# Transformer encoder layer with pooling, differential attention, gates and feed-forward

A Trainium2 kernel in Tile, and a series of changes to it. Each change is traced through the code, then its result is given.

The kernel works in two phases, and every large product except the attention scores, which take two, is three matmuls over high and low F32R parts that accumulate in one PSUM bank. Phase one normalises and transposes `x` into `hT`, runs eight heads as a pipeline of generators stepped in `ORDER`, and then computes the pooling and gate projections; its results go to `y_dram`, `p_dram` and `g_dram`. Phase two merges the gated branches into `mT`, adds the output projection to `x` in `y`, normalises into `h2T`, and runs the feed-forward layer in chunks that add into `y`. TensorE does matmuls and transposes, ScalarE the table functions and most high parts, VectorE and GpSimd most other arithmetic. Tile orders the engines, and tiles share slots by tag: 27 of 4 KiB in "U", eight in "W", two in "raw", and in phase two seven in "U2", four in "W2" and eight banks in "b".

## The reference

~~~python
import math
import jax, jax.numpy as jnp
from jax import lax
import numpy as np
D_MODEL = 1024
BATCH = 1
SEQ = 1024
DEPTH = 1
CHUNK = 64
Q_BLOCK = 128
POOL_WINDOWS = (2, 4, 8, 16)
N_POOL_GROUPS = len(POOL_WINDOWS)
POOL_GROUP_DIM = D_MODEL // 8
POOL_DIM = N_POOL_GROUPS * POOL_GROUP_DIM
N_HEADS = 8
HEAD_DIM = D_MODEL // 16
V_HEAD_DIM = 2 * HEAD_DIM
QK_DIM = N_HEADS * 2 * HEAD_DIM
V_DIM = N_HEADS * V_HEAD_DIM
IN_DIM = POOL_DIM + 2 * QK_DIM + V_DIM
D_FF = 4 * D_MODEL
N_BRANCHES = 2
EPS = 1e-6
kernel_name = "hybrid_pool_diffattn_gated_encoder"
def rmsnorm(x, g):
    xf = x.astype(jnp.float32)
    y = xf * lax.rsqrt(jnp.mean(xf * xf, axis=-1, keepdims=True) + EPS)
    return (y * g.astype(jnp.float32)).astype(x.dtype)
def head_rmsnorm(x, g):
    xf = x.astype(jnp.float32)
    return xf * lax.rsqrt(jnp.mean(xf * xf, axis=-1, keepdims=True) + EPS) * g.astype(jnp.float32)
def alibi_slopes(n):
    return jnp.asarray(np.array([2.0 ** (-8.0 * (i + 1) / n) for i in range(n)], dtype=np.float32))
def pool_mixer(u, w_grp, scale):
    B, S, _ = u.shape
    uf = u.astype(jnp.float32).reshape(B, S, N_POOL_GROUPS, POOL_GROUP_DIM)
    csum = jnp.pad(jnp.cumsum(uf, axis=1), ((0, 0), (1, 0), (0, 0), (0, 0)))
    t = jnp.arange(S)
    pooled = []
    for g, w in enumerate(POOL_WINDOWS):
        lo = jnp.maximum(t + 1 - w, 0)
        win_sum = csum[:, 1:, g] - csum[:, lo, g]
        cnt = (t + 1 - lo).astype(jnp.float32)
        pooled.append(win_sum / cnt[None, :, None])
    mixed = jnp.stack(pooled, axis=2) - uf
    y = jnp.einsum('bsgc,gcd->bsgd', mixed, w_grp.astype(jnp.float32))
    return (y.reshape(B, S, POOL_DIM) * scale.astype(jnp.float32)).astype(u.dtype)
def diff_attention(q, k, v, g_q, g_k, lam, g_sub, lambda_init):
    B, S = q.shape[0], q.shape[1]
    qn = head_rmsnorm(q, g_q) * (HEAD_DIM ** -0.5)
    kn = head_rmsnorm(k, g_k)
    vf = v.astype(jnp.float32)
    lam = lam.astype(jnp.float32)
    slopes = alibi_slopes(N_HEADS)
    pos = jnp.arange(S)
    key_chunk = pos // CHUNK
    nb = S // Q_BLOCK
    q_blocks = qn.reshape(B, nb, Q_BLOCK, N_HEADS, 2, HEAD_DIM).transpose(1, 0, 2, 3, 4, 5)
    q_pos = pos.reshape(nb, Q_BLOCK)
    neg = jnp.finfo(jnp.float32).min
    def block(args):
        qblk, qp = args
        s = jnp.einsum('bqhid,bkhid->bihqk', qblk, kn)
        dist = jnp.abs(qp[:, None] - pos[None, :]).astype(jnp.float32)
        bias = -slopes[:, None, None] * dist
        allowed = key_chunk[None, :] <= (qp // CHUNK)[:, None]
        s = jnp.where(allowed, s + bias, neg)
        p = jax.nn.softmax(s, axis=-1)
        a = p[:, 0] - lam * p[:, 1]
        return jnp.einsum('bhqk,bkhe->bqhe', a, vf)
    o = lax.map(block, (q_blocks, q_pos))
    o = o.transpose(1, 0, 2, 3, 4).reshape(B, S, N_HEADS, V_HEAD_DIM)
    o = head_rmsnorm(o, g_sub) * (1.0 - lambda_init)
    return o.reshape(B, S, V_DIM).astype(v.dtype)
def setup_inputs(seed: int = 0) -> dict:
    key = jax.random.key(seed)
    ks = jax.random.split(key, 20)
    f32 = jnp.float32
    def nrm(k, shape, fan_in):
        return jax.random.normal(k, shape, f32) * (fan_in ** -0.5)
    def gain(k, shape):
        return 1.0 + 0.05 * jax.random.normal(k, shape, f32)
    return {
        "x": jax.random.normal(ks[0], (BATCH, SEQ, D_MODEL), f32),
        "g_mix": gain(ks[1], (DEPTH, D_MODEL)),
        "w_in": nrm(ks[2], (DEPTH, D_MODEL, IN_DIM), D_MODEL),
        "w_pool_grp": nrm(ks[3], (DEPTH, N_POOL_GROUPS, POOL_GROUP_DIM, POOL_GROUP_DIM), POOL_GROUP_DIM),
        "pool_scale": gain(ks[4], (DEPTH, POOL_DIM)),
        "g_q": gain(ks[5], (DEPTH, HEAD_DIM)),
        "g_k": gain(ks[6], (DEPTH, HEAD_DIM)),
        "lambda_qk": 0.1 * jax.random.normal(ks[7], (DEPTH, 4, HEAD_DIM), f32),
        "g_sub": gain(ks[8], (DEPTH, V_HEAD_DIM)),
        "w_branch_pool": nrm(ks[9], (DEPTH, POOL_DIM, D_MODEL), POOL_DIM),
        "w_branch_attn": nrm(ks[10], (DEPTH, V_DIM, D_MODEL), V_DIM),
        "w_gate": nrm(ks[11], (DEPTH, D_MODEL, N_BRANCHES * D_MODEL), D_MODEL),
        "b_gate": 0.01 * jax.random.normal(ks[12], (DEPTH, N_BRANCHES * D_MODEL), f32),
        "w_out": nrm(ks[13], (DEPTH, D_MODEL, D_MODEL), D_MODEL),
        "g_ffn": gain(ks[14], (DEPTH, D_MODEL)),
        "w_up": nrm(ks[15], (DEPTH, D_MODEL, D_FF), D_MODEL),
        "w_down": nrm(ks[16], (DEPTH, D_FF, D_MODEL), D_FF),
    }
def reference(x, g_mix, w_in, w_pool_grp, pool_scale, g_q, g_k, lambda_qk, g_sub,
              w_branch_pool, w_branch_attn, w_gate, b_gate, w_out, g_ffn, w_up, w_down):
    B, S, _ = x.shape
    for l in range(DEPTH):
        lambda_init = 0.8 - 0.6 * math.exp(-0.3 * l)
        h = rmsnorm(x, g_mix[l])
        z = h @ w_in[l]
        u_pool = z[..., :POOL_DIM]
        q = z[..., POOL_DIM:POOL_DIM + QK_DIM].reshape(B, S, N_HEADS, 2, HEAD_DIM)
        k = z[..., POOL_DIM + QK_DIM:POOL_DIM + 2 * QK_DIM].reshape(B, S, N_HEADS, 2, HEAD_DIM)
        v = z[..., POOL_DIM + 2 * QK_DIM:].reshape(B, S, N_HEADS, V_HEAD_DIM)
        y_pool = pool_mixer(u_pool, w_pool_grp[l], pool_scale[l])
        lq = lambda_qk[l].astype(jnp.float32)
        lam = jnp.exp(jnp.sum(lq[0] * lq[1])) - jnp.exp(jnp.sum(lq[2] * lq[3])) + lambda_init
        y_attn = diff_attention(q, k, v, g_q[l], g_k[l], lam, g_sub[l], lambda_init)
        gates = jax.nn.sigmoid(h @ w_gate[l] + b_gate[l])
        merged = (gates[..., :D_MODEL] * (y_pool @ w_branch_pool[l])
                  + gates[..., D_MODEL:] * (y_attn @ w_branch_attn[l]))
        x = x + merged @ w_out[l]
        h2 = rmsnorm(x, g_ffn[l])
        x = x + jnp.square(jax.nn.relu(h2 @ w_up[l])) @ w_down[l]
    return x
_drawn_inputs = setup_inputs
def setup_inputs(seed=0):
    import zlib
    import numpy as np
    out = dict(_drawn_inputs(seed))
    spreads = {}
    factors = {'pool_scale': 2.671, 'g_q': 2.828, 'g_k': 2.782, 'g_sub': 2.739, 'b_gate': 8.0}
    for name, (base, spread) in spreads.items():
        noise = np.random.default_rng([zlib.crc32(name.encode()), seed]).standard_normal(out[name].shape)
        drawn = base * np.exp(spread * noise) if base else spread * noise
        out[name] = __import__('jax').numpy.asarray(drawn.astype(out[name].dtype))
    for name, factor in factors.items():
        out[name] = (out[name] * factor).astype(out[name].dtype)
    return out
~~~

## The kernel

This version passes the check below.

~~~python
from contextlib import ExitStack
import concourse.bass as bass
import concourse.tile as tile
from concourse import mybir
from concourse.masks import make_identity
from concourse._compat import with_exitstack
F32 = mybir.dt.float32
F32R = mybir.dt.float32r
I32 = mybir.dt.int32
AF = mybir.ActivationFunctionType
ALU = mybir.AluOpType
AX = mybir.AxisListType
PSUM = bass.MemoryType.PSUM
DRAM = bass.MemoryType.DRAM
P = 128
S = 1024
D = 1024
NT = S // P
NK = D // P
H = 8
HD = 64
POOLD = 512
WINDOWS = (2, 4, 8, 16)
EPS = 1e-6
MASKED = -1.0e30
BIG = 3.0e38
LAMBDA_INIT = 0.2
N_U = 27
N_W = 8
N_RAW = 2
N_U2 = 7
N_W2 = 4
N_SX = 2
N_Q = 2
N_S1 = 8
P2ONLY = 0
N_Z = 2
N_S = 2
N_T = 2
N_F = 1
N_FW = 4
N_FR = 3
N_FO = 3
O = "B1 I6 X-2 C2 H5 D2 G6 E3 F4 W-2 A0"
ORDER = [(w[0], int(w[1:])) for w in O.split()]
@with_exitstack
def encoder_kernel(
    ctx: ExitStack,
    tc: tile.TileContext,
    x: bass.AP,
    g_mix: bass.AP,
    w_in: bass.AP,
    w_pool_grp: bass.AP,
    pool_scale: bass.AP,
    g_q: bass.AP,
    g_k: bass.AP,
    lambda_qk: bass.AP,
    g_sub: bass.AP,
    w_branch_pool: bass.AP,
    w_branch_attn: bass.AP,
    w_gate: bass.AP,
    b_gate: bass.AP,
    w_out: bass.AP,
    g_ffn: bass.AP,
    w_up: bass.AP,
    w_down: bass.AP,
    out: bass.AP,
):
    nc = tc.nc
    x, out = x[0], out[0]
    w_in, w_gate, w_out = w_in[0], w_gate[0], w_out[0]
    w_branch_pool, w_branch_attn = w_branch_pool[0], w_branch_attn[0]
    w_up, w_down, w_pool_grp = w_up[0], w_down[0], w_pool_grp[0]
    const = ctx.enter_context(tc.tile_pool(name="const", bufs=1))
    upool = ctx.enter_context(tc.tile_pool(name="upool", bufs=N_U))
    wpool = ctx.enter_context(tc.tile_pool(name="wpool", bufs=N_W))
    rpool = ctx.enter_context(tc.tile_pool(name="rpool", bufs=N_RAW))
    dram = ctx.enter_context(tc.tile_pool(name="dram", bufs=1, space=DRAM))
    def ut(shape, dt, name):
        return upool.tile(shape, dt, tag="U", name=name)
    def wt(shape, name):
        return wpool.tile(shape, F32R, tag="W", name=name)
    def raw(shape, name):
        return rpool.tile(shape, F32, tag="raw", name=name)
    def f(ap):
        return ap.bitcast(F32)
    def split(hi, lo, src, lo_eng=None):
        nc.scalar.copy(hi, src)
        (lo_eng or nc.vector).tensor_tensor(lo, src, f(hi), op=ALU.subtract)
    def mm3(ps, lhs_hi, lhs_lo, rhs_hi, rhs_lo, first, last):
        nc.tensor.matmul(ps, lhs_hi, rhs_hi, start=first, stop=False)
        nc.tensor.matmul(ps, lhs_hi, rhs_lo, start=False, stop=False)
        nc.tensor.matmul(ps, lhs_lo, rhs_hi, start=False, stop=last)
    identf = const.tile([P, P], F32, name="identf")
    make_identity(nc, identf)
    identr = const.tile([P, P], F32R, name="identr")
    nc.vector.tensor_copy(identr, identf)
    mhalf = const.tile([P, 4], F32, name="mhalf")
    nc.gpsimd.memset(mhalf, -0.5)
    ones = const.tile([P, P], F32R, name="ones")
    nc.gpsimd.memset(f(ones), 1.0)
    onecol = const.tile([P, 1], F32, name="onecol")
    nc.gpsimd.memset(onecol, 1.0)
    inv = const.tile([P, 16], F32, name="inv")
    for i in range(16):
        nc.gpsimd.memset(inv[:, i : i + 1], 1.0 / (i + 1))
    cols = const.tile([P, 32], F32, name="cols")
    gs = const.tile([P, 1], F32, name="gs")
    y_dram = dram.tile([D, S], F32, name="y_dram")
    p_dram = dram.tile([POOLD, S], F32, name="p_dram")
    g_dram = dram.tile([2 * D, S], F32, name="g_dram")
    def rsq(dst, ss, n, c):
        nc.vector.tensor_scalar(dst, ss, c, EPS, op0=ALU.mult, op1=ALU.add)
        nc.gpsimd.tensor_tensor(dst, dst, mhalf[:, :n], op=ALU.pow)
    def norm_transpose(xt, gb, t, dst, small, trp, trtag):
        th, c0 = t // 4, (t % 4) * P
        hn = ut([P, D], F32, f"hn{t}")
        ss = small.tile([P, 1], F32, tag="ss", name=f"ss{t}", bufs=2)
        rs = small.tile([P, 1], F32, tag="rs", name=f"rs{t}", bufs=2)
        nc.scalar.activation(hn, xt, AF.Square, accum_out=ss)
        rsq(rs, ss, 1, 1.0 / D)
        nc.vector.scalar_tensor_tensor(hn, xt, rs, gb, op0=ALU.mult, op1=ALU.mult)
        for j in range(2):
            ps = trp.tile([P, 512], F32, tag=trtag, name=f"hps{t}_{j}")
            for i in range(4):
                k = 4 * j + i
                nc.tensor.transpose(ps[:, i * P : (i + 1) * P], hn[:, k * P : (k + 1) * P], identf)
            for i in range(2):
                kp = 2 * j + i
                src = ps[:, i * 256 : (i + 1) * 256].rearrange("p (a b) -> p a b", a=2)
                split(dst[kp, th, 0][:, :, c0 : c0 + P], dst[kp, th, 1][:, :, c0 : c0 + P], src)
    def alloc_T(prefix, th, n2=0):
        return {
            (kp, th, hl): (u2 if 2 * kp + hl < n2 else ut)([P, 2, 512], F32R, f"{prefix}{kp}_{th}_{hl}")
            for kp in range(NK // 2)
            for hl in range(2)
        }
    with ExitStack() as ph:
        sp = ph.enter_context(tc.tile_pool(name="sp", bufs=1))
        ps_z = ph.enter_context(tc.tile_pool(name="ps_z", bufs=N_Z, space=PSUM))
        ps_s = ph.enter_context(tc.tile_pool(name="ps_s", bufs=N_S, space=PSUM))
        ps_o = ph.enter_context(tc.tile_pool(name="ps_o", bufs=1, space=PSUM))
        ps_t = ph.enter_context(tc.tile_pool(name="ps_t", bufs=N_T, space=PSUM))
        ps_f = ph.enter_context(tc.tile_pool(name="ps_f", bufs=N_F, space=PSUM))
        fp = ph.enter_context(tc.tile_pool(name="fp", bufs=1))
        def s1(shape, dt, name):
            return sp.tile(shape, dt, tag="s1", name=name, bufs=N_S1)
        xs = {}
        def load_x(t):
            xs[t] = ut([P, D], F32, f"x{t}")
            nc.sync.dma_start(xs[t], x[t * P : (t + 1) * P, :])
        w_qkv = w_in[:, POOLD:].rearrange("(kk p) (s c) -> p kk s c", p=P, s=3)
        Wh = {}
        raws = {}
        def load_w(h, kp):
            rw = raw([P, 2, 384], f"rqkv{h}_{kp}")
            for i in range(2):
                nc.sync.dma_start(
                    rw[:, i, :].rearrange("p (s c) -> p s c", s=3),
                    w_qkv[:, 2 * kp + i, :, h * P : (h + 1) * P],
                )
            raws[h, kp] = rw
        load_x(0)
        gmb = ut([P, D], F32, "gmb")
        load_w(0, 0)
        nc.scalar.dma_start(gmb, g_mix[0].partition_broadcast(P))
        load_w(0, 1)
        for t in range(1, 4):
            load_x(t)
            if t < 3:
                load_w(0, t + 1)
        for t in range(4, NT):
            load_x(t)
        hT = {}
        rows = sp.tile([32, P], F32, name="rows")
        nc.gpsimd.memset(rows, 0.0)
        nc.sync.dma_start(rows[0:16, :], b_gate[0].rearrange("(r p) -> r p", p=P))
        nc.sync.dma_start(rows[16:20, :], pool_scale[0].rearrange("(r p) -> r p", p=P))
        nc.sync.dma_start(rows[20:21, :], g_sub)
        gqk = sp.tile([P, 2, HD], F32, name="gqk")
        nc.scalar.dma_start(gqk[:, 0, :], g_q[0].partition_broadcast(P))
        nc.scalar.dma_start(gqk[:, 1, :], g_k[0].partition_broadcast(P))
        lqk = s1([P, 4, HD], F32, "lqk")
        nc.scalar.dma_start(lqk, lambda_qk[0].partition_broadcast(P))
        dneg = sp.tile([P, S], F32, name="dneg")
        di = ut([P, S], I32, "di")
        nc.gpsimd.iota(di, pattern=[[-1, S]], base=S - P, channel_multiplier=1)
        nc.vector.tensor_copy(dneg, di)
        nc.vector.scalar_tensor_tensor(dneg, dneg, -1.0, dneg, op0=ALU.mult, op1=ALU.min)
        nc.gpsimd.memset(dneg[0:64, S - 64 : S], MASKED)
        def norm_x(t):
            if t % 4 == 0:
                hT.update(alloc_T("hT", t // 4))
            norm_transpose(xs.pop(t), gmb, t, hT, sp, ps_t, "tr")
        def split_w(h, kp, eng):
            rw = raws.pop((h, kp))
            for i in range(2):
                w = wt([P, 2, 384], f"wqkv{h}_{2 * kp + i}")
                split(w[:, 0, :], w[:, 1, :], rw[:, i, :], eng)
                Wh.setdefault(h, []).append(w)
        def small_params():
            cols_ps = ps_t.tile([P, 512], F32, tag="tr", name="cols_ps")
            nc.tensor.transpose(cols_ps[:, 0:32], rows, identf[0:32, 0:32])
            nc.vector.tensor_copy(cols, cols_ps[:, 0:32])
            nc.vector.tensor_scalar(gs, cols[:, 20:21], 1.0 - LAMBDA_INIT, None, op0=ALU.mult)
            nc.vector.scalar_tensor_tensor(
                gg, gqk[:, 0, :], HD ** -0.5, gqk[:, 1, :], op0=ALU.mult, op1=ALU.mult
            )
            nc.vector.tensor_tensor(lp, lqk[:, 0:4:2, :], lqk[:, 1:4:2, :], op=ALU.mult)
            nc.vector.tensor_reduce(ls, lp, axis=AX.X, op=ALU.add)
            nc.scalar.activation(ls, ls, AF.Exp)
            nc.vector.scalar_tensor_tensor(
                nlam, ls[:, 1:2], -LAMBDA_INIT, ls[:, 0:1], op0=ALU.add, op1=ALU.subtract
            )
        gg = sp.tile([P, HD], F32, name="gg")
        lp = sp.tile([P, 2, HD], F32, name="lp")
        ls = sp.tile([P, 2], F32, name="ls")
        nlam = sp.tile([P, 1], F32, name="nlam")
        KV = {}
        st = {}
        ATs = {}
        rzs = {}
        def head_start(h):
            ggh = sp.tile([P, HD], F32, tag="ggh", name=f"ggh{h}", bufs=2)
            nc.gpsimd.tensor_scalar(ggh, gg, 2.0 ** (h + 1), None, op0=ALU.mult)
            K = [ut([P, 2, 512], F32R, f"K{h}_{i}") for i in range(2)]
            V = [ut([P, 4, 2, P], F32R, f"V{h}_{i}") for i in range(2)]
            KV[h] = (K, V, ggh)
        def stage_qkv(h, t):
            th, c0 = t // 4, (t % 4) * P
            z = ps_z.tile([P, 512], F32, tag="z", name=f"z{h}_{t}")
            st[h, t] = {"z": z}
            for k in range(NK):
                l_hi = hT[k // 2, th, 0][:, k % 2, c0 : c0 + P]
                l_lo = hT[k // 2, th, 1][:, k % 2, c0 : c0 + P]
                w = Wh[h][k]
                mm3(z[:, 0:384], l_hi, l_lo, w[:, 0, :], w[:, 1, :], k == 0, k == NK - 1)
                yield
        def stage_prep(h, t):
            th = t // 4
            _, V, ggh = KV[h]
            z = st[h, t]["z"]
            sq = s1([P, 256], F32, f"sq{h}_{t}")
            ms = sp.tile([P, 4], F32, tag="ms", name=f"ms{h}_{t}", bufs=3)
            nc.scalar.activation(sq, z[:, 0:256], AF.Square)
            nc.vector.tensor_reduce(ms, sq.rearrange("p (a b) -> p a b", a=4), axis=AX.X, op=ALU.add)
            rsq(ms, ms, 4, 1.0 / HD)
            split(V[th][:, t % 4, 0, :], V[th][:, t % 4, 1, :], z[:, 256:384])
            qn = s1([P, 4, HD], F32, f"qn{h}_{t}")
            nc.vector.tensor_tensor(
                qn,
                z[:, 0:256].rearrange("p (a b) -> p a b", a=4),
                ms.unsqueeze(2).broadcast_to([P, 4, HD]),
                op=ALU.mult,
            )
            nc.gpsimd.tensor_tensor(
                qn[:, 2:4, :], qn[:, 2:4, :], ggh.unsqueeze(1).broadcast_to([P, 2, HD]), op=ALU.mult
            )
            sx = sp.tile([P, 4, 3, HD], F32R, tag="sx", name=f"sx{h}_{t}", bufs=N_SX)
            split(sx[:, :, 0, :], sx[:, :, 1, :], qn)
            nc.scalar.copy(sx[:, 0:2, 2, :], f(sx[:, 0:2, 0, :]))
            st[h, t] = {"sx": sx}
            yield
        def stage_qkT(h, t):
            th, c0 = t // 4, (t % 4) * P
            K = KV[h][0]
            sx = st[h, t]["sx"]
            tk = ps_t.tile([P, 512], F32R, tag="tr", name=f"tk{h}_{t}")
            for i in range(2):
                b = sx[:, 2 + i, :, :].rearrange("p a b -> p (a b)")
                nc.tensor.transpose(tk[:, i * P : (i + 1) * P], b[:, 0:P], identr)
            nc.scalar.copy(K[th][:, :, c0 : c0 + P], f(tk[:, 0:256]).rearrange("p (a b) -> p a b", a=2))
            tq = ps_t.tile([P, 512], F32R, tag="tr", name=f"tq{h}_{t}")
            for i in range(2):
                a = sx[:, i, :, :].rearrange("p a b -> p (a b)")
                nc.tensor.transpose(tq[:, (2 * i) * P : (2 * i + 1) * P], a[:, 0:P], identr)
                nc.tensor.transpose(tq[:, (2 * i + 1) * P : (2 * i + 2) * P], a[:, HD : HD + P], identr)
            Q = sp.tile([P, 4, P], F32R, tag="Q", name=f"Q{h}_{t}", bufs=N_Q)
            nc.vector.tensor_copy(Q, f(tq).rearrange("p (a b) -> p a b", a=4))
            st[h, t]["Q"] = Q
            yield
        def stage_scores(h, t):
            K, Q = KV[h][0], st[h, t]["Q"]
            n = (t + 1) * P
            if t < 4:
                sb = ut([P, 2, 512], F32, f"s{h}_{t}")
                s = [sb[:, 0, :], sb[:, 1, :]]
            else:
                s = [ut([P, S], F32, f"s{h}_{t}_{i}") for i in range(2)]
            nm = sp.tile([P, 2, 2], F32, tag="nm", name=f"nm{h}_{t}", bufs=3)
            Z = sp.tile([P, 2], F32, tag="Z", name=f"Z{h}_{t}", bufs=3)
            o0 = S - P - P * t
            for i in range(2):
                last = None
                for c in range(0, n, 512):
                    w = min(512, n - c)
                    sc = ps_s.tile([P, 512], F32, tag="sc", name=f"sc{h}_{t}_{i}_{c}")
                    rhs = K[c // 512][:, i, 0:w]
                    dst = sc[:, 0:w]
                    if w == P:
                        rhs = rhs.unsqueeze(1).broadcast_to([P, 2, P])
                        dst = sc[:, 0 : 2 * P].rearrange("p (a b) -> p a b", a=2)
                    nc.tensor.matmul(dst, Q[:, 2 * i, :], rhs, start=True, stop=False)
                    nc.tensor.matmul(dst, Q[:, 2 * i + 1, :], rhs, start=False, stop=True)
                    acc = nm[:, i, c // 512 : c // 512 + 1]
                    nc.vector.tensor_tensor_reduce(
                        out=s[i][:, c : c + w], in0=sc[:, 0:w], in1=dneg[:, o0 + c : o0 + c + w],
                        scale=-(2.0 ** -(h + 1)), scalar=BIG if last is None else last,
                        op0=ALU.add, op1=ALU.min, accum_out=acc,
                    )
                    last = acc
                    if c + 512 < n:
                        yield
                nc.scalar.activation(
                    s[i][:, 0:n], s[i][:, 0:n], AF.Exp, bias=last, scale=-1.0, accum_out=Z[:, i : i + 1]
                )
                if i == 0:
                    yield
            rz = sp.tile([P, 2], F32, tag="rz", name=f"rz{h}_{t}", bufs=8)
            nc.vector.reciprocal(rz, Z)
            cf = sp.tile([P, 1], F32, tag="cf", name=f"cf{h}_{t}", bufs=3)
            nc.vector.scalar_tensor_tensor(cf, rz[:, 1:2], Z[:, 0:1], nlam, op0=ALU.mult, op1=ALU.mult)
            nc.vector.scalar_tensor_tensor(
                s[0][:, 0:n], s[1][:, 0:n], cf, s[0][:, 0:n], op0=ALU.mult, op1=ALU.add
            )
            rzs[h, t] = rz
            st[h, t]["a"] = s[0]
            yield
        def new_AT(h, p):
            views, groups = {}, []
            for j in range(0, 2 * p + 2, 4):
                if 2 * p + 2 - j >= 4:
                    hi = ut([P, 4, 256], F32R, f"AT{h}_{p}_{j}h")
                    lo = ut([P, 4, 256], F32R, f"AT{h}_{p}_{j}l")
                else:
                    b = ut([P, 2, 2, 256], F32R, f"AT{h}_{p}_{j}")
                    hi, lo = b[:, 0], b[:, 1]
                groups.append((hi, lo))
                for i in range(min(4, 2 * p + 2 - j)):
                    views[j + i] = (hi[:, i, :], lo[:, i, :])
            for v in views[2 * p + 1]:
                nc.gpsimd.memset(f(v[:, 0:P]), 0.0)
            ATs[h, p] = (views, groups)
        def stage_aT(h, t):
            p, qc = t // 2, (t % 2) * P
            if t % 2 == 0:
                new_AT(h, p)
            groups = ATs[h, p][1]
            a = st[h, t]["a"]
            for j in range((t + 4) // 4):
                nb = min(4, t + 1 - 4 * j)
                ta = ps_t.tile([P, 512], F32, tag="tr", name=f"ta{h}_{t}_{j}")
                for i in range(nb):
                    nc.tensor.transpose(
                        ta[:, i * P : (i + 1) * P], a[:, (4 * j + i) * P : (4 * j + i + 1) * P], identf
                    )
                src = ta[:, 0 : nb * P].rearrange("p (a b) -> p a b", a=nb)
                hi, lo = groups[j]
                split(hi[:, 0:nb, qc : qc + P], lo[:, 0:nb, qc : qc + P], src)
                if j == (t + 4) // 4 - 1:
                    del st[h, t]
                yield
        def stage_pv(h, p):
            V, views = KV[h][1], ATs.pop((h, p))[0]
            po = ps_o.tile([P, 512], F32, tag="o", name=f"po{h}_{p}")
            nkt = 2 * p + 2
            for kt in range(nkt):
                v = V[kt // 4]
                mm3(
                    po[:, 0:256], v[:, kt % 4, 0, :], v[:, kt % 4, 1, :],
                    views[kt][0], views[kt][1], kt == 0, kt == nkt - 1,
                )
                if kt % 2 and kt < nkt - 1:
                    yield
            oS = s1([P, 256], F32, f"oS{h}_{p}")
            oq = s1([P, 256], F32, f"oq{h}_{p}")
            nc.scalar.activation(oq, po[:, 0:256], AF.Square)
            nc.vector.tensor_copy(oS, po[:, 0:256])
            st[h, p, "o"] = (po, oS, oq)
            yield
        def stage_ssq(h, p):
            po, oS, oq = st[h, p, "o"]
            for i in range(2):
                nc.tensor.matmul(
                    po[:, 256 + i : 257 + i], oq[:, i * P : (i + 1) * P], onecol, start=True, stop=True
                )
            r = sp.tile([P, 2], F32, tag="r", name=f"r{h}_{p}", bufs=2)
            rz2 = sp.tile([P, 2], F32, tag="rz2", name=f"rz2{h}_{p}", bufs=2)
            for i in range(2):
                rz = rzs.pop((h, 2 * p + i))
                nc.gpsimd.tensor_copy(rz2[:, i : i + 1], rz[:, 0:1])
            nc.vector.tensor_tensor(r, po[:, 256:258], rz2, op=ALU.mult)
            nc.vector.tensor_tensor(r, r, rz2, op=ALU.mult)
            nc.vector.tensor_scalar(r, r, 1.0 / P, EPS, op0=ALU.mult, op1=ALU.add)
            nc.gpsimd.tensor_tensor(r, r, mhalf[:, 0:2], op=ALU.pow)
            nc.gpsimd.tensor_tensor(r, r, rz2, op=ALU.mult)
            st[h, p, "o"] = (po, oS, r)
            yield
        def stage_norm(h, p):
            r = st[h, p, "o"][2]
            dh = s1([P, 2, P], F32R, f"dh{h}_{p}")
            dl = s1([P, 2, P], F32R, f"dl{h}_{p}")
            for i in range(2):
                nc.vector.tensor_scalar(dh[:, i, :], identf, r[:, i : i + 1], None, op0=ALU.mult)
                nc.vector.scalar_tensor_tensor(
                    dl[:, i, :], identf, r[:, i : i + 1], f(dh[:, i, :]), op0=ALU.mult, op1=ALU.subtract
                )
            st[h, p, "o"] += (dh, dl)
            yield
        def stage_scale(h, p):
            po, oS, r, dh, dl = st.pop((h, p, "o"))
            rb = po[:, 256:512].rearrange("p (a b) -> p a b", a=2)
            nc.tensor.matmul(rb, ones, dh, start=True, stop=False)
            nc.tensor.matmul(rb, ones, dl, start=False, stop=True)
            ys = s1([P, 256], F32, f"ys{h}_{p}")
            nc.vector.tensor_tensor(oS, oS, po[:, 256:512], op=ALU.mult)
            nc.scalar.activation(ys, oS, AF.Copy, scale=gs)
            nc.scalar.dma_start(y_dram[h * P : (h + 1) * P, p * 256 : (p + 1) * 256], ys)
            yield
        for kp in range(NK // 2):
            split_w(0, kp, nc.vector)
        norm_x(0)
        norm_x(1)
        small_params()
        N = H * NT
        def stage(w, g):
            h, t = divmod(g, NT)
            if w == "A":
                if t == 0:
                    head_start(h)
                yield from stage_qkv(h, t)
            elif w == "B":
                yield from stage_prep(h, t)
            elif w == "C":
                yield from stage_qkT(h, t)
            elif w == "D":
                yield from stage_scores(h, t)
            elif w == "E":
                yield from stage_aT(h, t)
            elif w == "F" and t % 2:
                yield from stage_pv(h, t // 2)
            elif w == "H" and t % 2:
                yield from stage_ssq(h, t // 2)
            elif w == "I" and t % 2:
                yield from stage_norm(h, t // 2)
            elif w == "G" and t % 2:
                yield from stage_scale(h, t // 2)
            elif w == "W" and t == 0 and h:
                for kp in range(NK // 2):
                    load_w(h, kp)
                    split_w(h, kp, nc.gpsimd)
            elif w == "X" and h == 0 and 2 <= t:
                norm_x(t)
        for g in range(-2, N + 8):
            gens = {}
            for tok in ORDER:
                if tok not in gens:
                    i = g - tok[1]
                    gens[tok] = stage(tok[0], i) if 0 <= i < N else iter(())
                next(gens[tok], None)
            for gen in gens.values():
                for _ in gen:
                    pass
        def fill_w(src, c0, name):
            ws = []
            for j in range(2):
                rw = fp.tile([P, 4, P], F32, tag="fr", name=f"fr{name}_{j}", bufs=N_FR)
                nc.sync.dma_start(
                    rw, src[j * 512 : (j + 1) * 512, c0 : c0 + P].rearrange("(kk p) c -> p kk c", p=P)
                )
                w = fp.tile([P, 2, 4, P], F32R, tag="fw", name=f"fw{name}_{j}", bufs=N_FW)
                split(w[:, 0], w[:, 1], rw, nc.gpsimd)
                ws.append(w)
            return ws
        def fill_proj(ws, th, name):
            ps = ps_f.tile([P, 512], F32, tag="f", name=name)
            for k in range(NK):
                w = ws[k // 4]
                mm3(
                    ps, w[:, 0, k % 4, :], w[:, 1, k % 4, :],
                    hT[k // 2, th, 0][:, k % 2, :], hT[k // 2, th, 1][:, k % 2, :], k == 0, k == NK - 1,
                )
            return ps
        def fo_tile(name):
            return fp.tile([P, 528], F32, tag="fo", name=name, bufs=N_FO)
        def pool_group(g):
            win = WINDOWS[g]
            ws = fill_w(w_in, g * P, f"pool{g}")
            rg = fp.tile([P, P], F32, tag="fr", name=f"rgrp{g}", bufs=N_FR)
            nc.sync.dma_start(rg, w_pool_grp[g])
            wg = fp.tile([P, 2, P], F32R, tag="fw", name=f"wgrp{g}", bufs=N_FW)
            split(wg[:, 0, :], wg[:, 1, :], rg, nc.gpsimd)
            u = fp.tile([P, S], F32, tag="fu", name=f"u{g}")
            for th in range(2):
                ps = fill_proj(ws, th, f"u{g}_{th}")
                nc.scalar.copy(u[:, th * 512 : (th + 1) * 512], ps)
                n0 = 16 * th
                src = u[:, 512 * th - n0 : 512 * (th + 1)]
                n = 512 + n0
                cur, sh = src, 1
                while sh < win:
                    nxt = fo_tile(f"sum{g}_{th}_{sh}")
                    nc.gpsimd.tensor_copy(nxt[:, 0:sh], cur[:, 0:sh])
                    nc.vector.tensor_tensor(nxt[:, sh:n], cur[:, sh:n], cur[:, 0 : n - sh], op=ALU.add)
                    cur = nxt
                    sh *= 2
                e = 0
                if th == 0:
                    e = win - 1
                    nc.vector.tensor_tensor(cur[:, 0:e], cur[:, 0:e], inv[:, 0:e], op=ALU.mult)
                    nc.vector.tensor_tensor(cur[:, 0:e], cur[:, 0:e], src[:, 0:e], op=ALU.subtract)
                e += n0
                nc.vector.scalar_tensor_tensor(
                    cur[:, e:n], cur[:, e:n], 1.0 / win, src[:, e:n], op0=ALU.mult, op1=ALU.subtract
                )
                m = fp.tile([P, 2, 512], F32R, tag="fw", name=f"mix{g}_{th}", bufs=N_FW)
                split(m[:, 0, :], m[:, 1, :], cur[:, n0:n])
                ps = ps_f.tile([P, 512], F32, tag="f", name=f"yp{g}_{th}")
                mm3(ps, wg[:, 0, :], wg[:, 1, :], m[:, 0, :], m[:, 1, :], True, True)
                yp = fo_tile(f"yps{g}_{th}")
                nc.scalar.activation(yp[:, 0:512], ps, AF.Copy, scale=cols[:, 16 + g : 17 + g])
                nc.scalar.dma_start(p_dram[g * P : (g + 1) * P, th * 512 : (th + 1) * 512], yp[:, 0:512])
        def gate_cols(c):
            ws = fill_w(w_gate, c * P, f"gate{c}")
            for th in range(2):
                ps = fill_proj(ws, th, f"g{c}_{th}")
                fo = fo_tile(f"go{c}_{th}")
                nc.scalar.activation(fo[:, 0:512], ps, AF.Identity, bias=cols[:, c : c + 1])
                nc.scalar.dma_start(g_dram[c * P : (c + 1) * P, th * 512 : (th + 1) * 512], fo[:, 0:512])
        for g in range(4):
            pool_group(g)
        for c in range(2 * NK):
            gate_cols(c)
    if P2ONLY:
        return
    u2pool = ctx.enter_context(tc.tile_pool(name="u2pool", bufs=N_U2))
    w2pool = ctx.enter_context(tc.tile_pool(name="w2pool", bufs=N_W2))
    tp = ctx.enter_context(tc.tile_pool(name="tp", bufs=3))
    pp = ctx.enter_context(tc.tile_pool(name="pp", bufs=8, space=PSUM))
    wcount = [0]
    def u2(shape, dt, name):
        return u2pool.tile(shape, dt, tag="U2", name=name)
    def wt(shape, name):
        wcount[0] += 1
        if wcount[0] % (N_W + N_W2) < N_W2:
            return w2pool.tile(shape, F32R, tag="W2", name=name)
        return wpool.tile(shape, F32R, tag="W", name=name)
    def bank(name):
        return pp.tile([P, 512], F32, tag="b", name=name)
    def tmp(name):
        return tp.tile([P, 512], F32, tag="t", name=name)
    def load_cols(src, c0, name, nk=NK):
        rw = raw([P, nk, P], f"r{name}")
        nc.sync.dma_start(rw, src[0 : nk * P, c0 : c0 + P].rearrange("(kk p) c -> p kk c", p=P))
        ws = []
        for j in range(0, nk, 4):
            w = wt([P, 2, 4, P], f"w{name}_{j}")
            split(w[:, 0], w[:, 1], rw[:, j : j + 4, :], nc.gpsimd)
            ws.append(w)
        return ws
    def load_rows(src, r0, c0, name):
        rw = raw([P, 2, 512], f"r{name}")
        nc.sync.dma_start(rw, src[r0 : r0 + 2 * P, c0 : c0 + 512].rearrange("(kk p) c -> p kk c", p=P))
        ws = []
        for j in range(2):
            w = wt([P, 2, 512], f"w{name}_{j}")
            split(w[:, 0], w[:, 1], rw[:, j, :], nc.gpsimd)
            ws.append(w)
        return ws
    def proj_T(ws, rhs, th, name, nk=NK):
        ps = bank(name)
        for k in range(nk):
            w = ws[k // 4]
            r_hi, r_lo = rhs(k, th)
            mm3(ps, w[:, 0, k % 4, :], w[:, 1, k % 4, :], r_hi, r_lo, k == 0, k == nk - 1)
        return ps
    def load_split(src, r0, name):
        rw = ut([P, S], F32, f"r{name}")
        nc.sync.dma_start(rw, src[r0 : r0 + P, :])
        ts = []
        for th in range(2):
            t = ut([P, 2, 512], F32R, f"{name}_{th}")
            split(t[:, 0, :], t[:, 1, :], rw[:, th * 512 : (th + 1) * 512])
            ts.append(t)
        return ts
    def gate(c, name):
        gt = ut([P, S], F32, name)
        nc.sync.dma_start(gt, g_dram[c * P : (c + 1) * P, :])
        nc.scalar.activation(gt, gt, AF.Sigmoid)
        return gt
    def pair(t):
        return t[:, 0, :], t[:, 1, :]
    ypT = [load_split(p_dram, g * P, f"ypT{g}") for g in range(4)]
    mp = []
    for d in range(NK):
        ws = load_cols(w_branch_pool, d * P, f"bp{d}", nk=4)
        gp = gate(d, f"gp{d}")
        m = ut([P, S], F32, f"mp{d}")
        for th in range(2):
            hs = slice(th * 512, (th + 1) * 512)
            ps = proj_T(ws, lambda k, th: pair(ypT[k][th]), th, f"bp{d}_{th}", nk=4)
            nc.vector.tensor_tensor(m[:, hs], ps, gp[:, hs], op=ALU.mult)
        mp.append(m)
    yT = [load_split(y_dram, h * P, f"yT{h}") for h in range(H)]
    mT = {}
    for d in range(NK):
        ws = load_cols(w_branch_attn, d * P, f"ba{d}")
        ga = gate(NK + d, f"ga{d}")
        for th in range(2):
            hs = slice(th * 512, (th + 1) * 512)
            ps = proj_T(ws, lambda k, th: pair(yT[k][th]), th, f"ba{d}_{th}")
            mg = tmp(f"mg{d}_{th}")
            nc.vector.tensor_tensor(mg, ps, ga[:, hs], op=ALU.mult)
            nc.gpsimd.tensor_tensor(mg, mg, mp[d][:, hs], op=ALU.add)
            t = (u2 if th == 0 and d < N_U2 else ut)([P, 2, 512], F32R, f"mT{d}_{th}")
            split(t[:, 0, :], t[:, 1, :], mg)
            mT[d, th] = t
    y = [None] * NT
    def out_proj(ws, t, dh):
        th, c0 = t // 4, (t % 4) * P
        if y[t] is None:
            y[t] = ut([P, D], F32, f"y{t}")
            nc.sync.dma_start(y[t], x[t * P : (t + 1) * P, :])
        ps = bank(f"op{t}_{dh}")
        for d in range(NK):
            mm3(
                ps, mT[d, th][:, 0, c0 : c0 + P], mT[d, th][:, 1, c0 : c0 + P],
                ws[d][:, 0, :], ws[d][:, 1, :], d == 0, d == NK - 1,
            )
        ys = y[t][:, dh * 512 : (dh + 1) * 512]
        nc.vector.tensor_tensor(ys, ps, ys, op=ALU.add)
    h2T = {}
    gfb = ut([P, D], F32, "gfb")
    nc.scalar.dma_start(gfb, g_ffn[0].partition_broadcast(P))
    def w_out_half(dh, tag):
        ws = []
        for d in range(0, NK, 2):
            ws += load_rows(w_out, d * P, dh * 512, f"o{tag}_{d}")
        return ws
    late = []
    def late_norm():
        if late:
            t = late.pop(0)
            if t % 4 == 0:
                h2T.update(alloc_T("h2T", t // 4, N_U2 if t else 0))
            norm_transpose(y[t], gfb, t, h2T, tp, pp, "b")
    for th, dh in ((0, 0), (0, 1), (1, 1), (1, 0)):
        if (th, dh) != (1, 1):
            ws = w_out_half(dh, f"{th}{dh}")
        for t in range(4 * th, 4 * th + 4):
            out_proj(ws, t, dh)
            if len(late) > 1 or dh == th:
                late_norm()
            if dh != th:
                late.append(t)
    while late:
        late_norm()
    def h2_rhs(k, th):
        return h2T[k // 2, th, 0][:, k % 2, :], h2T[k // 2, th, 1][:, k % 2, :]
    NC = w_up.shape[1] // 512
    for c in range(NC):
        uT = {}
        for i in range(4):
            ff = 4 * c + i
            ws = load_cols(w_up, ff * P, f"up{ff}")
            for th in range(2):
                ps = proj_T(ws, h2_rhs, th, f"up{ff}_{th}")
                rl = tmp(f"rl{ff}_{th}")
                nc.scalar.activation(rl, ps, AF.Relu)
                nc.gpsimd.tensor_tensor(rl, rl, rl, op=ALU.mult)
                uT[i, th] = ut([P, 2, 512], F32R, f"uT{ff}_{th}")
                split(uT[i, th][:, 0, :], uT[i, th][:, 1, :], rl)
        ws = {}
        for i in range(0, 4, 2):
            for dh in range(2):
                a, b = load_rows(w_down, (4 * c + i) * P, dh * 512, f"dn{4 * c + i}_{dh}")
                ws[i, dh], ws[i + 1, dh] = a, b
        for t in range(NT):
            th, c0 = t // 4, (t % 4) * P
            for dh in range(2):
                ps = bank(f"dn{c}_{t}_{dh}")
                for i in range(4):
                    mm3(
                        ps, uT[i, th][:, 0, c0 : c0 + P], uT[i, th][:, 1, c0 : c0 + P],
                        ws[i, dh][:, 0, :], ws[i, dh][:, 1, :], i == 0, i == 3,
                    )
                ys = y[t][:, dh * 512 : (dh + 1) * 512]
                nc.vector.tensor_tensor(ys, ps, ys, op=ALU.add)
                if c == NC - 1:
                    nc.sync.dma_start(out[t * P : (t + 1) * P, dh * 512 : (dh + 1) * 512], ys)
_INS = [
    "x", "g_mix", "w_in", "w_pool_grp", "pool_scale", "g_q", "g_k", "lambda_qk", "g_sub",
    "w_branch_pool", "w_branch_attn", "w_gate", "b_gate", "w_out", "g_ffn", "w_up", "w_down",
]
_OUTS = [((1, 1024, 1024), "float32")]
def kernel(**inputs):
    import numpy as _np
    import concourse.bacc as _bacc
    import concourse.tile as _tile
    from concourse import mybir as _mybir
    from concourse.bass_utils import run_bass_kernel_spmd as _run
    nc = _bacc.Bacc("TRN2", target_bir_lowering=False, num_devices=1)
    arrays, args = {}, []
    for name in _INS:
        a = _np.ascontiguousarray(inputs[name])
        arrays[f"in_{name}_dram"] = a
        args.append(nc.dram_tensor(f"in_{name}_dram", a.shape, _mybir.dt.from_np(a.dtype), kind="ExternalInput").ap())
    for i, (shape, dtype) in enumerate(_OUTS):
        dt = _mybir.dt.from_np(_np.dtype(dtype))
        args.append(nc.dram_tensor(f"out_{i}_dram", shape, dt, kind="ExternalOutput").ap())
    with _tile.TileContext(nc, schedule_with_timeline_sim=True) as tc:
        encoder_kernel(tc, *args)
    r = _run(nc, [arrays], core_ids=[0])
    got = tuple(r.results[0][f"out_{i}_dram"] for i in range(len(_OUTS)))
    return got[0]
~~~

## The check

Each version is built for the chip and then run in the instruction-level simulator with its race detector on. The run must end, and the outputs must be finite and agree with the reference within bounds. A version can fail by a data race (a PSUM bank conflict among them), a semaphore race, a deadlock, NaN or inf, wrong values, a read of memory that it has not written, or a refusal by the build. The simulator fills memory that was never written with NaN and refuses most reads of bytes that still belong to an earlier tile. Tile gives a tile its slot at its first write; tiles of one tag take their slots in the order in which the code first writes them, while other ready work may be reordered; a deadlock over slots is found when the kernel is built.

## Change 1, to the kernel above

~~~diff
--- before.py
+++ after.py
@@ -649,12 +649,10 @@
             ws = w_out_half(dh, f"{th}{dh}")
         for t in range(4 * th, 4 * th + 4):
             out_proj(ws, t, dh)
-            if len(late) > 1 or dh == th:
-                late_norm()
-            if dh != th:
-                late.append(t)
-    while late:
-        late_norm()
+            if (th, dh) in ((0, 1), (1, 0)):
+                if t == 4 * th:
+                    h2T.update(alloc_T("h2T", th, N_U2 if th else 0))
+                norm_transpose(y[t], gfb, t, h2T, tp, pp, "b")
     def h2_rhs(k, th):
         return h2T[k // 2, th, 0][:, k % 2, :], h2T[k // 2, th, 1][:, k % 2, :]
     NC = w_up.shape[1] // 512
~~~

The change stops using `late` and `late_norm`, and calls `norm_transpose` on `y[t]` directly after the second `out_proj` of that row tile. Two things are to be checked: whether both halves of `y[t]` hold their final sums when `norm_transpose` reads them, and whether tags "U" and "U2" have slots for `hn` and `h2T` at their first writes beside the live `mT` and `y` tiles.

Each `out_proj(ws, t, dh)` adds one 512-column half into `y[t]`. Rows 0 to 3 get their halves in passes (0, 0) and (0, 1), rows 4 to 7 in (1, 1) and (1, 0), and the new condition is true only in the second pass of each pair, after `out_proj`. Both adds therefore precede the `AF.Square` read of `y[t]`, and Tile makes that read wait for them.

In pass (0, 1) tag "U" holds `gfb`, `mT7_0`, eight `mT{d}_1`, four `y`, eight first-half `h2T` and an `hn`: 23 of 27. In pass (1, 0) `mT7_0` is finished; `gfb`, eight `mT{d}_1`, eight `y` and eight `h2T` make 25, and `hn4` with `h2T3_1_1` makes 27. `hn5` takes the slot of `hn4`, whose eight transposes come earlier in the code.

The other seven second-half `h2T` tiles use "U2". Its holders `mT0_0` to `mT6_0` are last read by `op3_1`, in pass (0, 1), before any of those seven is written.

Verdict: it passes the check.

Result: the version passed the check.

## Change 2, on top of change 1

~~~diff
--- before.py
+++ after.py
@@ -651,7 +651,7 @@
             out_proj(ws, t, dh)
             if (th, dh) in ((0, 1), (1, 0)):
                 if t == 4 * th:
-                    h2T.update(alloc_T("h2T", th, N_U2 if th else 0))
+                    h2T.update(alloc_T("h2T", th))
                 norm_transpose(y[t], gfb, t, h2T, tp, pp, "b")
     def h2_rhs(k, th):
         return h2T[k // 2, th, 0][:, k % 2, :], h2T[k // 2, th, 1][:, k % 2, :]
@@ -706,7 +706,7 @@
     for i, (shape, dtype) in enumerate(_OUTS):
         dt = _mybir.dt.from_np(_np.dtype(dtype))
         args.append(nc.dram_tensor(f"out_{i}_dram", shape, dt, kind="ExternalOutput").ap())
-    with _tile.TileContext(nc, schedule_with_timeline_sim=True) as tc:
+    with _tile.TileContext(nc) as tc:
         encoder_kernel(tc, *args)
     r = _run(nc, [arrays], core_ids=[0])
     got = tuple(r.results[0][f"out_{i}_dram"] for i in range(len(_OUTS)))
~~~

The change takes all sixteen `h2T` tiles from tag "U" and builds the `TileContext` without `schedule_with_timeline_sim=True`. Two things are to be checked: whether "U" has slots for the second half of `h2T` while `out_proj` still has `mT` tiles to read, and whether the order chosen without that option lets every tile of tag "b" be written and released.

`alloc_T("h2T", th)` leaves `n2` at 0, so all eight second-half tiles come from `ut`. When `norm_transpose` starts on `y[4]` in pass (1, 0), "U" holds `gfb`, eight first-half `h2T`, `y0` to `y7` and `mT0_1` to `mT7_1`: 25 of 27. `hn4` is the 26th and `h2T0_1_0` the 27th; `h2T0_1_1` takes the slot of `hn4` after its transposes. `h2T1_1_0`, the target of the next split from `hps4_0`, finds 27 held. The `mT` tiles are released only after the matmuls into `op7_0`.

In "b" the order of first writes runs `hps4_0`, `hps4_1`, `op5_0`, `hps5_0`, `hps5_1`, `op6_0`, and later `op7_0`. `hps5_0` is transposed from `hn5`, and `hn5` stands in "U" behind the six `h2T` tiles still without a slot. So `h2T1_1_0` waits for `op7_0`, `op7_0` stands behind `hps5_0`, `hps5_0` waits for `hn5`, and `hn5` stands behind `h2T1_1_0`. The scheduling option leaves the order within a tag to the code, so the circle is closed under it or without it.

Verdict: it deadlocks.

Result: the version deadlocked.

~~~text
DeadlockException: Deadlock detected!
Tile rdn0_0_11029 (needed by I-11030, InstDMACopy from kernel.py::563) is waiting for a slot of tag 'raw' of pool 'rpool' (bufs=2); all of that tag's slots are held by rup2_10889, rup3_10959.
Tile wup2_0_10891 (needed by I-10892, InstTensorCopy from kernel.py::88) is waiting for a slot of tag 'W' of pool 'wpool' (bufs=8); all of that tag's slots are held by wo10_0_0_10507, wo10_0_1_10510, wo10_2_0_10515, wo10_2_1_10518, wo10_4_0_10523, wo10_4_1_10526, wo10_6_0_10531, wup1_4_10824.
[cut]
~~~

## Change 3, on top of change 1

~~~diff
--- before.py
+++ after.py
@@ -145,38 +145,14 @@
         fp = ph.enter_context(tc.tile_pool(name="fp", bufs=1))
         def s1(shape, dt, name):
             return sp.tile(shape, dt, tag="s1", name=name, bufs=N_S1)
-        xs = {}
-        def load_x(t):
-            xs[t] = ut([P, D], F32, f"x{t}")
-            nc.sync.dma_start(xs[t], x[t * P : (t + 1) * P, :])
-        w_qkv = w_in[:, POOLD:].rearrange("(kk p) (s c) -> p kk s c", p=P, s=3)
-        Wh = {}
-        raws = {}
-        def load_w(h, kp):
-            rw = raw([P, 2, 384], f"rqkv{h}_{kp}")
-            for i in range(2):
-                nc.sync.dma_start(
-                    rw[:, i, :].rearrange("p (s c) -> p s c", s=3),
-                    w_qkv[:, 2 * kp + i, :, h * P : (h + 1) * P],
-                )
-            raws[h, kp] = rw
-        load_x(0)
-        gmb = ut([P, D], F32, "gmb")
-        load_w(0, 0)
-        nc.scalar.dma_start(gmb, g_mix[0].partition_broadcast(P))
-        load_w(0, 1)
-        for t in range(1, 4):
-            load_x(t)
-            if t < 3:
-                load_w(0, t + 1)
-        for t in range(4, NT):
-            load_x(t)
-        hT = {}
         rows = sp.tile([32, P], F32, name="rows")
         nc.gpsimd.memset(rows, 0.0)
         nc.sync.dma_start(rows[0:16, :], b_gate[0].rearrange("(r p) -> r p", p=P))
         nc.sync.dma_start(rows[16:20, :], pool_scale[0].rearrange("(r p) -> r p", p=P))
         nc.sync.dma_start(rows[20:21, :], g_sub)
+        gmb = ut([P, D], F32, "gmb")
+        nc.scalar.dma_start(gmb, g_mix[0].partition_broadcast(P))
+        hT = {}
         gqk = sp.tile([P, 2, HD], F32, name="gqk")
         nc.scalar.dma_start(gqk[:, 0, :], g_q[0].partition_broadcast(P))
         nc.scalar.dma_start(gqk[:, 1, :], g_k[0].partition_broadcast(P))
@@ -188,16 +164,27 @@
         nc.vector.tensor_copy(dneg, di)
         nc.vector.scalar_tensor_tensor(dneg, dneg, -1.0, dneg, op0=ALU.mult, op1=ALU.min)
         nc.gpsimd.memset(dneg[0:64, S - 64 : S], MASKED)
-        def norm_x(t):
+        def load_x(t):
             if t % 4 == 0:
                 hT.update(alloc_T("hT", t // 4))
-            norm_transpose(xs.pop(t), gmb, t, hT, sp, ps_t, "tr")
-        def split_w(h, kp, eng):
-            rw = raws.pop((h, kp))
-            for i in range(2):
-                w = wt([P, 2, 384], f"wqkv{h}_{2 * kp + i}")
-                split(w[:, 0, :], w[:, 1, :], rw[:, i, :], eng)
-                Wh.setdefault(h, []).append(w)
+            xt = ut([P, D], F32, f"x{t}")
+            nc.sync.dma_start(xt, x[t * P : (t + 1) * P, :])
+            norm_transpose(xt, gmb, t, hT, sp, ps_t, "tr")
+        w_qkv = w_in[:, POOLD:].rearrange("(kk p) (s c) -> p kk s c", p=P, s=3)
+        Wh = {}
+        def load_w(h):
+            Wh[h] = []
+            for kp in range(NK // 2):
+                rw = raw([P, 2, 384], f"rqkv{h}_{kp}")
+                for i in range(2):
+                    nc.sync.dma_start(
+                        rw[:, i, :].rearrange("p (s c) -> p s c", s=3),
+                        w_qkv[:, 2 * kp + i, :, h * P : (h + 1) * P],
+                    )
+                for i in range(2):
+                    w = wt([P, 2, 384], f"wqkv{h}_{2 * kp + i}")
+                    split(w[:, 0, :], w[:, 1, :], rw[:, i, :], nc.gpsimd)
+                    Wh[h].append(w)
         def small_params():
             cols_ps = ps_t.tile([P, 512], F32, tag="tr", name="cols_ps")
             nc.tensor.transpose(cols_ps[:, 0:32], rows, identf[0:32, 0:32])
@@ -413,14 +400,12 @@
             nc.tensor.matmul(rb, ones, dh, start=True, stop=False)
             nc.tensor.matmul(rb, ones, dl, start=False, stop=True)
             ys = s1([P, 256], F32, f"ys{h}_{p}")
-            nc.vector.tensor_tensor(oS, oS, po[:, 256:512], op=ALU.mult)
-            nc.scalar.activation(ys, oS, AF.Copy, scale=gs)
+            nc.vector.scalar_tensor_tensor(ys, oS, gs, po[:, 256:512], op0=ALU.mult, op1=ALU.mult)
             nc.scalar.dma_start(y_dram[h * P : (h + 1) * P, p * 256 : (p + 1) * 256], ys)
             yield
-        for kp in range(NK // 2):
-            split_w(0, kp, nc.vector)
-        norm_x(0)
-        norm_x(1)
+        load_x(0)
+        load_w(0)
+        load_x(1)
         small_params()
         N = H * NT
         def stage(w, g):
@@ -446,11 +431,9 @@
             elif w == "G" and t % 2:
                 yield from stage_scale(h, t // 2)
             elif w == "W" and t == 0 and h:
-                for kp in range(NK // 2):
-                    load_w(h, kp)
-                    split_w(h, kp, nc.gpsimd)
+                load_w(h)
             elif w == "X" and h == 0 and 2 <= t:
-                norm_x(t)
+                load_x(t)
         for g in range(-2, N + 8):
             gens = {}
             for tok in ORDER:
@@ -637,13 +620,6 @@
         for d in range(0, NK, 2):
             ws += load_rows(w_out, d * P, dh * 512, f"o{tag}_{d}")
         return ws
-    late = []
-    def late_norm():
-        if late:
-            t = late.pop(0)
-            if t % 4 == 0:
-                h2T.update(alloc_T("h2T", t // 4, N_U2 if t else 0))
-            norm_transpose(y[t], gfb, t, h2T, tp, pp, "b")
     for th, dh in ((0, 0), (0, 1), (1, 1), (1, 0)):
         if (th, dh) != (1, 1):
             ws = w_out_half(dh, f"{th}{dh}")
@@ -706,7 +682,7 @@
     for i, (shape, dtype) in enumerate(_OUTS):
         dt = _mybir.dt.from_np(_np.dtype(dtype))
         args.append(nc.dram_tensor(f"out_{i}_dram", shape, dt, kind="ExternalOutput").ap())
-    with _tile.TileContext(nc, schedule_with_timeline_sim=True) as tc:
+    with _tile.TileContext(nc) as tc:
         encoder_kernel(tc, *args)
     r = _run(nc, [arrays], core_ids=[0])
     got = tuple(r.results[0][f"out_{i}_dram"] for i in range(len(_OUTS)))
~~~

The change loads each `x` tile just before its `norm_transpose`, merges weight loading and splitting into `load_w`, fuses the scaling in `stage_scale`, and drops the timeline-simulation option. Two things are to be checked: whether `ys` still equals `oS` times `gs` times the broadcast in `po`, and whether the new order of first writes in tags "U", "raw" and "W" lets every tile get its slot.

`scalar_tensor_tensor(ys, oS, gs, po[:, 256:512], op0=ALU.mult, op1=ALU.mult)` forms `(oS * gs) * po`, the same three factors as the two instructions it replaces. `gs` is one value per partition, and `po` is the only tensor input from PSUM, within the one that the Trainium skill's PSUM page allows VectorE. The two matmuls into `rb` precede it, and Tile makes it wait.

In "U" each `load_x` now adds one `x` and one `hn`. The fullest loading point is `load_x(7)` at `g` = 5: sixteen `hT`, `gmb`, `V0_0`, `V0_1`, `K0_0`, `s0_2`, `AT0_0_0`, `x7`, `hn7`, or 24 of 27. With `x`, `hn` and `gmb` gone, eleven remain for the heads. At `g` = 9 two `K0`, two `V0`, `V1_0`, `s0_6_0`, `s0_7_0` and four `AT0_3` tiles use them, once `stage_pv(0, 2)` has freed its `AT` tiles. `s0_7_1` follows when the transposes of `s0_6_0` are done.

`load_w` splits each "raw" tile directly after its DMAs, so two slots serve four. Head 1's "W" tiles wait for `stage_qkv(0, 7)`, which needs only `hT`, head 0's weights and a "z" bank.

Verdict: it passes the check.

Result: the version passed the check.

## Change 4, to the kernel above

~~~diff
--- before.py
+++ after.py
@@ -26,10 +26,10 @@
 BIG = 3.0e38
 LAMBDA_INIT = 0.2
 N_U = 27
-N_W = 8
+N_W = 9
 N_RAW = 2
 N_U2 = 7
-N_W2 = 4
+N_W2 = 3
 N_SX = 2
 N_Q = 2
 N_S1 = 8
~~~

The change raises `N_W` from 8 to 9 and lowers `N_W2` from 4 to 3, so their sum stays 12. Two things are to be checked: whether `wpool` with nine slots fits in SBUF beside all the pools open together with `sp` and `fp`, and whether the alternation in `wt` asks "W" and "W2" only for slots whose earlier tiles can be released.

The SBUF pools open together with `fp` are `const`, `upool`, `wpool`, `rpool` and `sp`; `dram` takes no SBUF. A tag's slot is as large as its largest tile, so "U" is 27 × 4 = 108 KiB per partition, "W" is 9 × 4 = 36 because of `[P, 2, 512]` in the second phase, and "raw" is 2 × 4 = 8. In `sp`, "s1" takes 8, `dneg` 4, "sx" 6, "Q" 4, and `rows`, `gqk`, `lp`, `gg` and "ggh" 2.25, so more than 24. In `fp`, "fr" takes 6, "fw" 16, "fu" 4, and three `fo` tiles of 2112 bytes just over 6, so more than 32.

That adds to more than 108 + 36 + 8 + 24 + 32 = 208 KiB, before `const` with its three 512-byte tiles. The Trainium skill's SBUF page leaves about 208 KiB usable. The slot cut from `w2pool` gives nothing back here, since that pool opens only after `with ExitStack() as ph:` has closed.

The alternation in `wt` is consistent: of every twelve tiles three go to "W2" and nine to "W". The build stops before it matters, because `fp` has no room.

Verdict: the build refuses it.

Result: the version was refused by the build.

~~~text
ValueError: Not enough space for pool "fp" with 32.1875 kb per partition, max_allocated=0 in MemoryType.SB. There was 28.875 kb per partition left
  Pool allocated at kernel.py:145
  line 712, in kernel: encoder_kernel(tc, *args)
~~~

## Change 5, to the kernel above

~~~diff
--- before.py
+++ after.py
@@ -177,6 +177,9 @@
         nc.sync.dma_start(rows[0:16, :], b_gate[0].rearrange("(r p) -> r p", p=P))
         nc.sync.dma_start(rows[16:20, :], pool_scale[0].rearrange("(r p) -> r p", p=P))
         nc.sync.dma_start(rows[20:21, :], g_sub)
+        gmb = ut([P, D], F32, "gmb")
+        nc.scalar.dma_start(gmb, g_mix[0].partition_broadcast(P))
+        hT = {}
         gqk = sp.tile([P, 2, HD], F32, name="gqk")
         nc.scalar.dma_start(gqk[:, 0, :], g_q[0].partition_broadcast(P))
         nc.scalar.dma_start(gqk[:, 1, :], g_k[0].partition_broadcast(P))
~~~

The change adds, after the loads into `rows`, a second allocation and load of `gmb` and a second `hT = {}`. Two things are to be checked: whether tag "U" has a slot for every tile with both `gmb` tiles in its order of first writes, and whether `norm_x` and the later readers of `hT` use the `gmb` and `hT` that were filled.

The first writes in "U" are now `x0`, the first `gmb`, `x1` to `x7`, the second `gmb`, `di`, `hn0` and the first half of `hT`. The first `gmb` has one accessor, its own DMA. Tile's release of a tile depends on its accessors, so that slot returns when the DMA has landed. Without it, the fullest point of the loading is 24 of 27: at `g` = 5, sixteen `hT`, the second `gmb`, `x7`, `hn7`, `V0_0`, `V0_1`, `K0_0`, `s0_2` and `AT0_0_0`; at `g` = 3, with `x5` to `x7` live and only `V0_0`, `K0_0` and `s0_0` from the head, also 24. After `norm_x(7)` the second `gmb` is released too, so both loads have left the tag before the later heads fill it.

`norm_x` passes `gmb` and `hT` by name in `norm_transpose(xs.pop(t), gmb, t, hT, sp, ps_t, "tr")`, and Python resolves them at the call. `norm_x(0)` runs after both new assignments, so it reads the second `gmb`, whose DMA Tile makes it wait for. The dictionary replaced was empty; `norm_x` fills the new one, and `stage_qkv` and `fill_proj` read the same name.

Verdict: it passes the check.

Result: the version passed the check.

## Change 6, on top of change 3

~~~diff
--- before.py
+++ after.py
@@ -153,6 +153,8 @@
         gmb = ut([P, D], F32, "gmb")
         nc.scalar.dma_start(gmb, g_mix[0].partition_broadcast(P))
         hT = {}
+        hT.update(alloc_T("hT", 0))
+        hT.update(alloc_T("hT", 1))
         gqk = sp.tile([P, 2, HD], F32, name="gqk")
         nc.scalar.dma_start(gqk[:, 0, :], g_q[0].partition_broadcast(P))
         nc.scalar.dma_start(gqk[:, 1, :], g_k[0].partition_broadcast(P))
@@ -165,8 +167,6 @@
         nc.vector.scalar_tensor_tensor(dneg, dneg, -1.0, dneg, op0=ALU.mult, op1=ALU.min)
         nc.gpsimd.memset(dneg[0:64, S - 64 : S], MASKED)
         def load_x(t):
-            if t % 4 == 0:
-                hT.update(alloc_T("hT", t // 4))
             xt = ut([P, D], F32, f"x{t}")
             nc.sync.dma_start(xt, x[t * P : (t + 1) * P, :])
             norm_transpose(xt, gmb, t, hT, sp, ps_t, "tr")
@@ -595,7 +595,7 @@
             mg = tmp(f"mg{d}_{th}")
             nc.vector.tensor_tensor(mg, ps, ga[:, hs], op=ALU.mult)
             nc.gpsimd.tensor_tensor(mg, mg, mp[d][:, hs], op=ALU.add)
-            t = (u2 if th == 0 and d < N_U2 else ut)([P, 2, 512], F32R, f"mT{d}_{th}")
+            t = (u2 if len(mT) < N_U2 else ut)([P, 2, 512], F32R, f"mT{d}_{th}")
             split(t[:, 0, :], t[:, 1, :], mg)
             mT[d, th] = t
     y = [None] * NT
~~~

The change allocates both halves of `hT` before any `load_x`, and gives "U2" to the first seven `mT` tiles in creation order. Two things are to be checked: whether "U2" slots come free for the second half of `h2T` without waiting on work that must follow its writes, and whether "U" has slots for the remaining `mT` tiles beside `y`, `gfb` and `h2T`.

`len(mT) < N_U2` counts both halves, so "U2" gets `mT0_0`, `mT0_1`, `mT1_0`, `mT1_1`, `mT2_0`, `mT2_1` and `mT3_0`. The four `th` = 0 tiles are released after `op3_1`. `mT0_1`, `mT1_1` and `mT2_1` are read by every `out_proj` of rows 4 to 7, the last into `op7_0`. In `norm_transpose` of `y[4]` the splits from `hps4_0` put `h2T0_1_0`, `h2T0_1_1`, `h2T1_1_0` and `h2T1_1_1` into the four free slots. `h2T2_1_0`, first written from `hps4_1`, finds seven held.

In "b", `op6_0` and `op7_0` stand behind `hps5_0`, which needs `hn5`. In "U", `hn5` stands behind `h2T3_1_1`, the low part computed from `h2T3_1_0`, which is seventh in "U2" behind `h2T2_1_0`. So `h2T2_1_0` waits for `op7_0`, that for `hn5`, and that for `h2T2_1_0`: a deadlock.

Tag "U" itself has room: `gfb`, eight `y`, eight first-half `h2T`, `mT3_1` to `mT7_1`, `hn4` and `h2T3_1_1` make 24 of 27. The earlier `alloc_T` of `hT` takes no slot before the first writes.

Verdict: it deadlocks.

Result: the version deadlocked.

~~~text
DeadlockException: Deadlock detected!
Tile rdn0_0_10997 (needed by I-10998, InstDMACopy from kernel.py::546) is waiting for a slot of tag 'raw' of pool 'rpool' (bufs=2); all of that tag's slots are held by rup2_10857, rup3_10927.
Tile wup2_0_10859 (needed by I-10860, InstTensorCopy from kernel.py::88) is waiting for a slot of tag 'W' of pool 'wpool' (bufs=8); all of that tag's slots are held by wo10_0_0_10475, wo10_0_1_10478, wo10_2_0_10483, wo10_2_1_10486, wo10_4_0_10491, wo10_4_1_10494, wo10_6_0_10499, wup1_4_10792.
Tile h2T2_1_0_10535 (needed by I-10560, InstTensorCopy from kernel.py::88) is waiting for a slot of tag 'U2' of pool 'u2pool' (bufs=7); all of that tag's slots are held by h2T0_1_0_10531, h2T0_1_1_10532, h2T1_1_0_10533, h2T1_1_1_10534, mT0_1_9457, mT1_1_9530, mT2_1_9603.
[cut]
~~~
